# A change to a kernel

A Trainium2 kernel in raw Bass. Each change is traced through the code before it is run; then its result is given, and at the end why.

## The inputs

From the reference program:

~~~python
D_MODEL = 1024
BATCH = 1
SEQ = 512
DEPTH = 1
HEAD_DIM = 64
NSA_HEADS = 8
NSA_KV = 2
SWA_HEADS = 8
SWA_KV = 1
CMP_STRIDE = 16
CMP_LEN = 2 * CMP_STRIDE
CMP_HIDDEN = 256
SEL_LEN = 64
SEL_TOPN = 16
SEL_LOCAL = 2
NSA_WINDOW = 512
SWA_WINDOW = 128
Q_BLOCK = 128
D_FF = 2816
ROPE_THETA = 10000.0
RMS_EPS = 1e-6
FFN_HALF = 0.5
NEG_INF = -1e30
FORCE = 1e9
NSA_Q_W = NSA_HEADS * HEAD_DIM
NSA_KV_W = NSA_KV * HEAD_DIM
NSA_GATE_W = 3 * NSA_HEADS
SWA_Q_W = SWA_HEADS * HEAD_DIM
SWA_KV_W = SWA_KV * HEAD_DIM
IN_WIDTHS = (NSA_Q_W, NSA_KV_W, NSA_KV_W, NSA_KV_W, NSA_KV_W, NSA_KV_W, NSA_KV_W, NSA_GATE_W,
             SWA_Q_W, SWA_KV_W, SWA_KV_W, D_MODEL, D_MODEL)
MIX_WIDTH = D_MODEL
HG_WIDTH = MIX_WIDTH // 2
HG_HEADS = 4
HG_DK = HG_WIDTH // HG_HEADS
HG_CHUNK = 64
S5_WIDTH = MIX_WIDTH - HG_WIDTH
S5_GROUP = 16
S5_GROUPS = S5_WIDTH // S5_GROUP
S5_STATE = 64
IN_WIDTH = 4 * HG_WIDTH + S5_WIDTH
PEER_HEADS = 8
PEER_NKEYS = 128
PEER_TOPK = 16
PEER_QDIM = 256
def setup_inputs(seed=0):
    out = dict(first_inputs(seed))
    for name, value in second_inputs(seed + 1).items():
        if name != "x":
            out[name + "_2"] = value
    return out
def setup_inputs(seed=0):
    import zlib
    import numpy as np
    out = dict(_drawn_inputs(seed))
    spreads = {}
    factors = {'norm_ffn1': 5.092,
     'norm_mix': 8.0,
     'cmp_pe_k': 8.0,
     'cmp_pe_v': 10.223,
     'swa_sinks': 42.266,
     'norm_ffn2': 5.856,
     'ada_b_2': 5.795,
     'norm_mix_w_2': 8.0,
     'norm_ffn_w_2': 49.72,
     'hg_lower_bounds_2': 8.0,
     'hg_gnorm_w_2': 24.949,
     's5_a_re_2': 64.0,
     's5_a_im_2': 26.144,
     's5_log_dt_2': 31.584,
     's5_b_re_2': 35.992,
     's5_b_im_2': 34.72,
     's5_c_re_2': 37.264,
     's5_c_im_2': 32.512,
     's5_glu_w_2': 6.06,
     's5_glu_b_2': 64.0,
     'final_norm_w_2': 8.407}
    for name, (base, spread) in spreads.items():
        noise = np.random.default_rng([zlib.crc32(name.encode()), seed]).standard_normal(out[name].shape)
        drawn = base * np.exp(spread * noise) if base else spread * noise
        out[name] = jnp.asarray(drawn.astype(out[name].dtype))
    for name, factor in factors.items():
        out[name] = (out[name] * factor).astype(out[name].dtype)
    return out
~~~

## The kernel

This version passes the check below. Parts that the changes do not touch are left out, as marked.

~~~python
from contextlib import ExitStack
import numpy as np
import concourse.bass as bass
from concourse import mybir
F32 = mybir.dt.float32
F32R = mybir.dt.float32r
I32 = mybir.dt.int32
BF16 = mybir.dt.bfloat16
U32 = mybir.dt.uint32
ALU = mybir.AluOpType
ACT = mybir.ActivationFunctionType
AX = mybir.AxisListType
P = 128
T = 512
D = 1024
KD = D // P
FF = 2816
KF = FF // P
HD = 64
QT = T // P
CMP = 31
# ... lines 22 to 25 left out
BANKS = 8
SCALE = HD ** -0.5
TWO_PI = 2.0 * np.pi
Q0, KSL, KWN, SQ0, SK, KCA, KCB, VSL, VWN, SVG = 0, 4, 5, 6, 10, 11, 12, 13, 14, 15
ROPED = 11
PROJ = 16
# ... lines 32 to 41 left out
    def __init__(self, ctx, nc, name, base=0):
        self.sem = ctx.enter_context(nc.semaphore(name))
# ... lines 44 to 50 left out
        self.sem = ctx.enter_context(nc.semaphore(name))
        self.n = 0
    def then(self, eng, ins):
        self.n += 1
        ins.then_inc(self.sem, 1)
        eng.wait_ge(self.sem, self.n)
# ... lines 57 to 60 left out
        self.nc, self.ctx, self.dram = nc, ctx, dram
# ... lines 62 to 68 left out
        self.ident = self.sbuf("ident", [P, P])
# ... lines 70 to 72 left out
        self.ps = ctx.enter_context(nc.psum_tensor("ps", [P, BANKS, T], F32))
        self.dve_steps = Steps(ctx, nc, "dve_steps")
# ... lines 75 to 88 left out
    def sbuf(self, name, shape, dtype=F32, ctx=None):
        self.names[name] = self.names.get(name, 0) + 1
        if self.names[name] > 1:
            name = f"{name}_{self.names[name]}"
        return (ctx or self.ctx).enter_context(self.nc.sbuf_tensor(name, shape, dtype))
# ... lines 94 to 96 left out
        at, n = VEC[name]
# ... lines 98 to 102 left out
class Stream:
# ... lines 104 to 108 left out
        for _, groups in chunks:
# ... lines 110 to 152 left out
    def multiply(self, pe):
        k = self.k
        with pe.Fori(0, self.iters) as i:
            seen = [0] * BANKS
            for j, (_, groups) in enumerate(self.chunks):
                p = j % PARTS
                pe.wait_ge(k.low_ready[p].sem, i * (self.n // PARTS) + k.low_ready[p].at(j // PARTS + 1))
                for bank, out, parts, opens, closes, before in groups:
                    if opens:
                        pe.wait_ge(k.emptied[bank].sem, i * self.opened[bank] + k.emptied[bank].at(seen[bank]))
# ... lines 163 to 186 left out
    per = -(-kin // KD)
# ... lines 188 to 194 left out
def split_tiles(k, name, source, to, at=0):
    nc = k.nc
    tiles = source.shape[1]
    with ExitStack() as tmp:
        rounded = Signal(tmp, nc, f"{name}_rounded")
        with nc.Block() as block:
            @block.scalar
            def _(act):
                for t in range(tiles):
                    act.activation(to.high[:, at + t], source[:, t], ACT.Copy).then_inc(rounded.sem, 1)
            @block.vector
            def _(dve):
                for t in range(tiles):
                    dve.wait_ge(rounded.sem, t + 1)
                    dve.tensor_tensor(to.low[:, at + t], source[:, t], to.high[:, at + t].bitcast(F32), ALU.subtract)
# ... lines 210 to 214 left out
        def _(sp):
            sp.dma_start(k.h[:], h_in).then_inc(k.first_ready.sem, 16)
            sp.dma_start(k.vecs[:], k.dram["vecs"]).then_inc(k.first_ready.sem, 16)
            sp.wait_ge(k.first_ready.sem, 32)
        @block.tensor
        def _(pe):
            for p in range(PARTS):
                pe.sem_inc(k.used[p].sem, 1)
        @block.vector
        def _(dve):
            dve.memset(k.ones[:], 1.0)
            for b in range(BANKS):
                dve.sem_inc(k.emptied[b].sem, 1)
        @block.gpsimd
        def _(pool):
            for p in range(PARTS):
                pool.sem_inc(k.low_ready[p].sem, 2)
            k.pool_steps.then(pool, pool.memset(k.ident[:], 0.0))
            k.pool_steps.then(pool, pool.affine_select(out=k.ident[:], in_=k.ident[:], compare_op=ALU.not_equal,
                                                       fill=1.0, base=0, pattern=[[-1, P]], channel_multiplier=1))
def norm(k, gain, out, shift=None, plain=None):
    nc = k.nc
    with ExitStack() as tmp:
        sq = k.sbuf("norm_squares", [P, KD, T], ctx=tmp)
        scaled = sq if plain is None else plain
        with nc.Block() as block:
            @block.scalar
            def _(act):
# ... lines 243 to 246 left out
                if plain is None:
                    for t in range(KD):
                        act.wait_ge(k.scaled_ready.sem, k.scaled_ready.at(t + 1))
                        act.activation(out.high[:, t], sq[:, t], ACT.Copy).then_inc(k.rounded_ready.sem, 1)
            @block.tensor
            def _(pe):
                for t in range(KD):
                    pe.wait_ge(k.squares_ready.sem, k.squares_ready.at(t + 1))
                    mm = pe.matmul(k.ps[:, 0], k.ones[:], sq[:, t], start=t == 0, stop=t == KD - 1)
                mm.then_inc(k.sumsq_ready.sem, 1)
            @block.vector
            def _(dve):
# ... lines 259 to 265 left out
                for t in range(KD):
                    ins = dve.scalar_tensor_tensor(scaled[:, t], k.h[:, t], gain[:, t:t + 1], k.rs[:],
                                                   ALU.mult, ALU.mult)
                    if shift is not None:
                        k.dve_steps.then(dve, ins)
                        ins = dve.tensor_scalar(scaled[:, t], scaled[:, t], shift[:, t:t + 1], None, ALU.add)
                    ins.then_inc(k.scaled_ready.sem, 1)
# ... lines 273 to 284 left out
    per = -(-kin // KD)
    with k.nc.Block() as block:
        @block.sync
        def _(sp):
            stream.load(sp)
        @block.gpsimd
        def _(pool):
            stream.split_low(pool)
        @block.scalar
        def _(act):
            stream.scalar(act)
        @block.tensor
        def _(pe):
            stream.multiply(pe)
        @block.vector
        def _(dve):
            with dve.Fori(0, stream.iters) as i:
                for t in range(4):
                    stream.wait_products(dve, i, t * per + per - 1)
                    by = scale if isinstance(scale, float) else scale[:, bass.ds(i * 4 + t, 1)]
                    dve.scalar_tensor_tensor(one(k.h, i * 4 + t), k.ps[:, t], by, one(k.h, i * 4 + t),
                                             ALU.mult, ALU.add).then_inc(k.emptied[t].sem, 1)
    stream.finish()
def ffn(k, name, gain, sig):
    nc = k.nc
    norm(k, gain, k.u)
    with ExitStack() as ctx:
# ... lines 312 to 316 left out
        with nc.Block() as block:
            @block.sync
            def _(sp):
                stream.load(sp)
            @block.gpsimd
            def _(pool):
                stream.split_low(pool)
            @block.tensor
            def _(pe):
                stream.multiply(pe)
# ... lines 327 to 342 left out
            def _(dve):
                with dve.Fori(0, stream.iters) as i:
                    for t in range(2):
# ... lines 346 to 354 left out
                        dve.tensor_tensor(one(hid.low, i * 2 + t), product[:, t], one(hid.high, i * 2 + t).bitcast(F32),
                                          ALU.subtract).then_inc(low_ready[t].sem, 1)
# ... lines 357 to 367 left out
    step = lambda ins: k.dve_steps.then(dve, ins)
# ... lines 369 to 379 left out
def copy_tiles(k, weights, tiles, dst, moving, sigmoid=False):
    stream = plain_stream(k, weights, tiles, 4, KD, moving)
    with k.nc.Block() as block:
        @block.sync
        def _(sp):
            stream.load(sp)
        @block.gpsimd
        def _(pool):
            stream.split_low(pool)
        @block.tensor
        def _(pe):
            stream.multiply(pe)
        if sigmoid:
            @block.scalar
            def _(act):
                def epilogue(i, j):
                    stream.wait_products(act, i, j)
                    act.activation(one(dst, i * 4 + j), k.ps[:, j], ACT.Sigmoid).then_inc(k.emptied[j].sem, 1)
                stream.scalar(act, epilogue)
        else:
            @block.scalar
            def _(act):
                stream.scalar(act)
            @block.vector
            def _(dve):
                with dve.Fori(0, stream.iters) as i:
                    for t in range(4):
                        stream.wait_products(dve, i, t)
                        dve.tensor_copy(one(dst, i * 4 + t), k.ps[:, t]).then_inc(k.emptied[t].sem, 1)
    stream.finish()
def rope_tables(k, c, ctx):
    nc = k.nc
    with ExitStack() as tmp:
# ... lines 413 to 417 left out
        with nc.Block() as block:
            @block.sync
            def _(sp):
                sp.dma_start(raw[:], k.dram["positions"].to_broadcast((P, T))).then_inc(loads.sem, 16)
            @block.vector
            def _(dve):
                dve.wait_ge(loads.sem, 16)
                k.dve_steps.then(dve, dve.tensor_copy(posf[:], raw[:]))
                k.dve_steps.then(dve, dve.tensor_scalar(posf[:], posf[:], k.vec("freq"), None, ALU.mult))
                reduce_angle(k, dve, posf[:], turns[:], c.sin[:], c.cos[:])
                dve.sem_inc(reduced.sem, 1)
            @block.scalar
            def _(act):
                act.wait_ge(reduced.sem, 1)
                act.activation(c.sin[:], c.sin[:], ACT.Sin)
                act.activation(c.cos[:], c.cos[:], ACT.Sin)
            @block.gpsimd
            def _(pool):
# ... lines 436 to 446 left out
                pool.affine_select(out=c.causal[:], in_=c.causal[:], compare_op=ALU.is_ge, fill=NEG, base=0,
# ... lines 448 to 450 left out
                pool.affine_select(out=c.seen[:], in_=c.seen[:], compare_op=ALU.is_ge, fill=NEG, base=-31,
                                   pattern=[[P, QT], [-16, CMP]], channel_multiplier=1)
                pool.affine_select(out=c.some[:], in_=c.some[:], compare_op=ALU.is_ge, fill=0.0, base=-31,
                                   pattern=[[P, QT]], channel_multiplier=1)
def rope(k, c, proj):
    nc = k.nc
    with ExitStack() as tmp:
        part = k.sbuf("rope_part", [P, 2, T], ctx=tmp)
        turned = Signal(tmp, nc, "halves_turned")
        roped = Signal(tmp, nc, "tile_roped")
        with nc.Block() as block:
            @block.tensor
            def _(pe):
                for t in range(ROPED):
                    if t >= 2:
                        pe.wait_ge(roped.sem, t - 1)
                    pe.matmul(k.ps[:, t % 2], c.rot[:], proj[:, t], start=True, stop=True).then_inc(turned.sem, 1)
            @block.vector
            def _(dve):
                for t in range(ROPED):
                    dve.wait_ge(turned.sem, t + 1)
                    dve.tensor_tensor(part[:, 0], k.ps[:, t % 2], c.sin[:], ALU.mult)
                    k.dve_steps.then(dve, dve.tensor_tensor(part[:, 1], proj[:, t], c.cos[:], ALU.mult))
                    dve.tensor_tensor(proj[:, t], part[:, 0], part[:, 1], ALU.add).then_inc(roped.sem, 1)
                    dve.wait_ge(roped.sem, t + 1)
def compress(k, c, proj):
    nc = k.nc
    with ExitStack() as tmp:
# ... lines 479 to 481 left out
        blocks = k.sbuf("cmp_blocks", [P, 32, 2, CMP], ctx=tmp)
        hid = k.sbuf("cmp_hid", [P, 2, 2, 2 * CMP], ctx=tmp)
        part = k.sbuf("cmp_part", [P, 2, CMP], ctx=tmp)
        loads = Signal(tmp, nc, "cmp_loaded")
        made = Signal(tmp, nc, "cmp_blocks_made")
        first = Signal(tmp, nc, "cmp_first_done")
        act_done = Signal(tmp, nc, "cmp_hid_ready")
        second = Signal(tmp, nc, "cmp_second_done")
        copied = Signal(tmp, nc, "cmp_keys_copied")
        turned = Signal(tmp, nc, "cmp_keys_turned")
        with nc.Block() as block:
            @block.sync
            def _(sp):
                sp.dma_start(pe_k[:], k.dram["cmp_pe"]).then_inc(loads.sem, 16)
                sp.dma_start(w2[:], k.dram["cmp_w2"]).then_inc(loads.sem, 16)
                sp.dma_start(w1[:], k.dram["cmp_w1"]).then_inc(loads.sem, 16)
            @block.tensor
            def _(pe):
                pe.wait_ge(loads.sem, 48)
                pe.wait_ge(made.sem, 4)
                for kv in range(2):
                    rows = slice(HD * kv, HD * (kv + 1))
                    for t in range(2):
                        for l in range(32):
                            mm = pe.matmul(k.ps[:, 2 * kv + t, 0:2 * CMP], w1[rows, l, t * P:(t + 1) * P],
                                           blocks[rows, l].rearrange("p g c -> p (g c)"),
                                           start=l == 0, stop=l == 31)
                        mm.then_inc(first.sem, 1)
                pe.wait_ge(act_done.sem, 4)
                for t in range(2):
                    mm = pe.matmul(k.ps[:, 4, 0:2 * CMP], w2[:, t, 0:P], hid[:, 0, t], start=t == 0, stop=t == 1)
                mm.then_inc(second.sem, 1)
                for g in range(2):
                    for t in range(2):
                        mm = pe.matmul(k.ps[0:CMP, 5, g * HD:(g + 1) * HD], hid[:, 1, t, g * CMP:(g + 1) * CMP],
                                       w2[:, t, P:P + HD], start=t == 0, stop=t == 1)
                mm.then_inc(second.sem, 1)
                pe.wait_ge(copied.sem, 2)
                pe.matmul(k.ps[:, 6, 0:CMP], c.rot[:], c.kcmp[:], start=True, stop=True).then_inc(turned.sem, 1)
            @block.scalar
            def _(act):
                for n in range(4):
                    act.wait_ge(first.sem, n + 1)
                    act.activation(hid[:, n // 2, n % 2], k.ps[:, n, 0:2 * CMP], ACT.Gelu_apprx_tanh)\
                       .then_inc(act_done.sem, 1)
            @block.vector
            def _(dve):
                dve.wait_ge(loads.sem, 48)
                for g in range(2):
                    strides = proj[:, KCA + g].rearrange("p (c l) -> p l c", l=16)
                    for half in range(2):
                        pos = pe_k[:, half * 16:(half + 1) * 16].unsqueeze(2).to_broadcast((P, 16, CMP))
                        dve.tensor_tensor(blocks[:, half * 16:(half + 1) * 16, g], strides[:, :, half:half + CMP],
                                          pos, ALU.add).then_inc(made.sem, 1)
                dve.wait_ge(second.sem, 2)
                for g in range(2):
                    rows = slice(HD * g, HD * (g + 1))
                    dve.tensor_copy(c.kcmp[rows], k.ps[rows, 4, g * CMP:(g + 1) * CMP]).then_inc(copied.sem, 1)
                dve.tensor_copy(c.vcmp[0:CMP], k.ps[0:CMP, 5, 0:P])
                dve.wait_ge(turned.sem, 1)
                last = slice(31, T, 16)
                dve.tensor_tensor(part[:, 0], k.ps[:, 6, 0:CMP], c.sin[:, last], ALU.mult)
                k.dve_steps.then(dve, dve.tensor_tensor(part[:, 1], c.kcmp[:], c.cos[:, last], ALU.mult))
                dve.tensor_tensor(c.kcmp[:], part[:, 0], part[:, 1], ALU.add)
def token_major(k, name, sources, dst):
    nc = k.nc
    n_banks = -(-len(sources) // 4)
    with ExitStack() as tmp:
        turned = Signal(tmp, nc, f"{name}_turned")
        copied = Signal(tmp, nc, f"{name}_copied")
        with nc.Block() as block:
            @block.tensor
            def _(pe):
                for b in range(n_banks):
                    if b >= BANKS:
                        pe.wait_ge(copied.sem, b - BANKS + 1)
                    for n in range(4 * b, min(4 * b + 4, len(sources))):
                        tr = pe.transpose(k.ps[:, b % BANKS, (n % 4) * P:(n % 4 + 1) * P], sources[n], k.ident[:])
                    tr.then_inc(turned.sem, 1)
            @block.vector
            def _(dve):
                for b in range(n_banks):
                    dve.wait_ge(turned.sem, b + 1)
# ... lines 565 to 581 stand in the diff
        turned = Signal(tmp, nc, "nsa_turned")
        copied_a = Signal(tmp, nc, "nsa_copied_by_act")
# ... lines 584 to 591 stand in the diff
                def score(n):
                    qt, j, g = units[n]
                    rows, keys = slice(HD * g, HD * (g + 1)), (qt + 1) * P
                    q = proj[rows, Q0 + j, qt * P:(qt + 1) * P]
# ... lines 596 to 652 stand in the diff
                    qt, b = units[n][0], n % 2
# ... lines 654 to 690 stand in the diff
    with ExitStack() as tmp:
        probs = k.sbuf("swa_probs", [P, 2, 2 * P], ctx=tmp)
        keyed = k.sbuf("swa_keyed", [P, 2, 2, P], ctx=tmp)
        peak = k.sbuf("swa_peak", [P, 2], ctx=tmp)
        sums = k.sbuf("swa_sums", [P, 2, 2], ctx=tmp)
        share = k.sbuf("swa_share", [P, 1], ctx=tmp)
        scored = Signal(tmp, nc, "swa_scored")
        peaked = Signal(tmp, nc, "swa_peaked")
        exped = Signal(tmp, nc, "swa_exped")
        turned = Signal(tmp, nc, "swa_turned")
        copied = Signal(tmp, nc, "swa_copied")
        mixed = Signal(tmp, nc, "swa_mixed")
        summed = Signal(tmp, nc, "swa_summed")
        with nc.Block() as block:
            @block.tensor
            def _(pe):
                def score(n):
                    qt, j, g = units[n]
                    rows, lo = slice(HD * g, HD * (g + 1)), max(qt - 1, 0) * P
                    if n >= 2:
                        pe.wait_ge(exped.sem, n - 1)
                    pe.matmul(k.ps[:, n % 2, 0:(qt + 1) * P - lo], proj[rows, SQ0 + j, qt * P:(qt + 1) * P],
                              proj[rows, SK, lo:(qt + 1) * P], start=True, stop=True).then_inc(scored.sem, 1)
                score(0)
                for n, (qt, j, g) in enumerate(units):
                    b, blocks = n % 2, min(qt, 1) + 1
                    if n + 1 < len(units):
                        score(n + 1)
                    pe.wait_ge(exped.sem, n + 1)
                    if n >= 2:
                        pe.wait_ge(copied.sem, n - 1)
                    for m in range(blocks):
                        tr = pe.transpose(k.ps[:, 2 + b, m * P:(m + 1) * P], probs[:, b, m * P:(m + 1) * P], k.ident[:])
                    tr.then_inc(turned.sem, 1)
                    pe.wait_ge(copied.sem, n + 1)
                    if n >= 2:
                        pe.wait_ge(summed.sem, n - 1)
                    for m in range(blocks):
                        mm = pe.matmul(k.ps[:, 4 + b, 0:HD], keyed[:, b, m], vtok[:, 2, qt - blocks + 1 + m, 0:HD],
                                       start=m == 0, stop=m == blocks - 1)
                    mm.then_inc(mixed.sem, 1)
            @block.scalar
            def _(act):
                for n, (qt, j, g) in enumerate(units):
                    b, head, width = n % 2, 4 * g + j, (min(qt, 1) + 1) * P
                    act.wait_ge(peaked.sem, n + 1)
                    if n >= 2:
                        act.wait_ge(turned.sem, n - 1)
                        act.wait_ge(summed.sem, n - 1)
                    act.activation(probs[:, b, 0:width], k.ps[:, b, 0:width], ACT.Exp, bias=peak[:, b:b + 1],
                                   scale=SCALE, accum_out=sums[:, b, 0:1])
                    act.activation(sums[:, b, 1:2], k.vec("sinks")[:, head:head + 1], ACT.Exp,
                                   bias=peak[:, b:b + 1]).then_inc(exped.sem, 1)
                    act.wait_ge(turned.sem, n + 1)
                    if n >= 2:
                        act.wait_ge(mixed.sem, n - 1)
                    act.activation(keyed[:, b, 0:width // P], k.ps[:, 2 + b, 0:width].rearrange("p (a n) -> p a n", n=P),
                                   ACT.Copy).then_inc(copied.sem, 1)
            @block.vector
            def _(dve):
                def peaks(n):
                    qt, j, g = units[n]
                    b, head, blocks = n % 2, 4 * g + j, min(qt, 1) + 1
                    dve.wait_ge(scored.sem, n + 1)
                    if blocks == 2:
                        dve.tensor_tensor(k.ps[:, b, 0:P], k.ps[:, b, 0:P], c.before[:], ALU.add)
                    own = k.ps[:, b, (blocks - 1) * P:blocks * P]
                    k.dve_steps.then(dve, dve.tensor_tensor(own, own, c.causal[:], ALU.add))
                    if n >= 2:
                        dve.wait_ge(exped.sem, n - 1)
                    k.dve_steps.then(dve, dve.tensor_reduce(peak[:, b:b + 1], k.ps[:, b, 0:blocks * P], AX.X, ALU.max))
                    k.dve_steps.then(dve, dve.scalar_tensor_tensor(peak[:, b:b + 1], peak[:, b:b + 1], SCALE,
                                                                   k.vec("sinks")[:, head:head + 1], ALU.mult, ALU.max))
                    dve.tensor_scalar(peak[:, b:b + 1], peak[:, b:b + 1], -1.0, None, ALU.mult)\
                       .then_inc(peaked.sem, 1)
                peaks(0)
                for n, (qt, j, g) in enumerate(units):
                    b, head = n % 2, 4 * g + j
                    if n + 1 < len(units):
                        peaks(n + 1)
                    dve.wait_ge(mixed.sem, n + 1)
                    k.dve_steps.then(dve, dve.tensor_tensor(share[:], sums[:, b, 0:1], sums[:, b, 1:2], ALU.add))
                    k.dve_steps.then(dve, dve.reciprocal(share[:], share[:]))
                    dve.tensor_scalar(o[:, qt, HD * head:HD * (head + 1)], k.ps[:, 4 + b, 0:HD], share[:], None,
                                      ALU.mult).then_inc(summed.sem, 1)
                    dve.wait_ge(summed.sem, n + 1)
def branches(k, weights, gates, o, merged):
# ... lines 778 to 784 left out
    with ExitStack() as tmp:
        part = k.sbuf("branch_part", [P, 2, T], ctx=tmp)
        added = Signal(tmp, nc, "branch_added")
        with nc.Block() as block:
            @block.sync
            def _(sp):
                stream.load(sp)
            @block.gpsimd
            def _(pool):
                stream.split_low(pool)
            @block.tensor
            def _(pe):
                stream.multiply(pe)
            @block.scalar
            def _(act):
                stream.scalar(act)
# ... lines 801 to 817 left out
def mixer1(k):
    nc = k.nc
    norm(k, k.vec("norm_mix"), k.u)
    with ExitStack() as ctx:
        c = Mixer1()
        o_t = k.sbuf("o_t", [P, KD, T], ctx=ctx)
        with ExitStack() as inner:
            proj = k.sbuf("proj", [P, PROJ, T], ctx=inner)
# ... lines 826 to 838 left out
            vtok = k.sbuf("vtok", [P, 3, QT, P], ctx=inner)
# ... lines 840 to 855 left out
CHUNK = 16
NCH = T // CHUNK
# ... lines 858 to 860 left out
def modulation(k):
    nc = k.nc
    with ExitStack() as tmp:
# ... lines 864 to 868 left out
        with nc.Block() as block:
# ... lines 870 to 879 left out
            def _(act):
                act.activation(cond[:], k.vec("c_2"), ACT.Silu).then_inc(ready.sem, 1)
            @block.tensor
            def _(pe):
                pe.wait_ge(ready.sem, 1)
                with pe.Fori(0, iters) as i:
                    for s in range(SLOTS):
                        pe.wait_ge(k.loaded[s].sem, i * 16 + k.loaded[s].at(16))
                        pe.wait_ge(added[s].sem, i + 1)
                        for x in range(KD):
                            mm = pe.matmul(k.ps[:, s, 0:1], k.ring[:, s, x * P:(x + 1) * P], cond[:, x:x + 1],
                                           start=x == 0, stop=x == KD - 1)
                        mm.then_inc(read[s].sem, 1)
# ... lines 893 to 907 left out
        def _(dve):
            dve.scalar_tensor_tensor(out, scale, 1.0, k.vec(name), ALU.add, ALU.mult)
def hgrn(k, proj, out):
# ... lines 911 to 913 left out
    heads = lambda ap: ap.rearrange("p h (c j) -> p h c j", j=CHUNK)
    with ExitStack() as outer:
# ... lines 916 to 919 left out
        with ExitStack() as tmp:
# ... lines 921 to 923 left out
            with nc.Block() as block:
                @block.scalar
                def _(act):
                    act.activation(q, q, ACT.Silu).then_inc(sig_ready.sem, 1)
                    act.activation(proj[:, G:G + 4], proj[:, G:G + 4], ACT.Silu).then_inc(sig_ready.sem, 1)
                    act.activation(f[:], proj[:, F:F + 4], ACT.Sigmoid).then_inc(sig_ready.sem, 1)
                    act.wait_ge(lb_ready.sem, 1)
                    act.activation(lb[:, 0:2], lb[:, 0:2], ACT.Exp).then_inc(sig_ready.sem, 1)
                @block.vector
                def _(dve):
# ... lines 934 to 936 left out
                    dve.tensor_tensor(lb[:, 1], k.vec("lb1"), lb[:, 2], ALU.subtract).then_inc(lb_ready.sem, 1)
# ... lines 938 to 942 left out
                    for h in range(HEADS2):
                        ins = dve.tensor_scalar(f[:, h], f[:, h], lb[:, 1, h:h + 1], lb[:, 0, h:h + 1],
# ... lines 945 to 955 left out
def hgrn_within(k, lanes, heads, q, f, key, v, out):
    nc = k.nc
    with ExitStack() as tmp:
# ... lines 959 to 963 left out
        scored = Signal(tmp, nc, "hg_lag_scored")
        with nc.Block() as block:
            @block.gpsimd
            def _(pool):
                fl = lanes(f)
                for lag in range(1, CHUNK):
                    if lag == 1:
                        ins = pool.tensor_tensor(qf[:, :, 1:], lanes(q)[:, :, 1:], fl[:, :, 1:], ALU.mult)
                    else:
                        pool.wait_ge(decayed.sem, lag - 1)
                        pool.wait_ge(paired.sem, lag)
                        ins = pool.tensor_tensor(qf[:, :, lag:], qf[:, :, lag:], fl[:, :, 1:CHUNK - lag + 1], ALU.mult)
                    ins.then_inc(decayed.sem, 1)
            @block.tensor
            def _(pe):
                for lag in range(CHUNK):
                    w = (CHUNK - lag) * NCH
                    pe.wait_ge(paired.sem, lag + 1)
                    for h in range(HEADS2):
                        mm = pe.matmul(k.ps[:, 4 * (lag % 2) + h, 0:w], k.ones[:],
                                       qk[:, lag % 2, h * w:(h + 1) * w], start=True, stop=True)
                    mm.then_inc(scored.sem, 1)
            @block.vector
            def _(dve):
                kl = lanes(key)
                def pairs(lag):
# ... lines 990 to 993 left out
                    if lag >= 2:
                        dve.wait_ge(scored.sem, lag - 1)
# ... lines 996 to 998 left out
                for lag in range(CHUNK):
# ... lines 1000 to 1002 left out
                    dve.wait_ge(scored.sem, lag + 1)
                    score = k.ps[:, 4 * (lag % 2):4 * (lag % 2) + 4, 0:NCH * w].rearrange("p h (c j) -> p h c j", j=w)
# ... lines 1005 to 1011 left out
def hgrn_across(k, lanes, q, f, key, start, v, out):
    nc = k.nc
    per = T // (HEADS2 * CHUNK)
    with ExitStack() as tmp:
        rest = k.sbuf("hg_rest", [P, HEADS2, T], ctx=tmp)
        ktok = k.sbuf("hg_ktok", [CHUNK, 2, HEADS2 * P], ctx=tmp)
        vtok = k.sbuf("hg_vtok", [CHUNK, 2, HEADS2 * P], ctx=tmp)
        state = k.sbuf("hg_state", [P, 2, HEADS2, P], ctx=tmp)
        prepared = Signal(tmp, nc, "hg_prepared")
        turned = Signal(tmp, nc, "hg_turned")
        copied = Signal(tmp, nc, "hg_copied")
# ... lines 1023 to 1026 left out
        with nc.Block() as block:
            @block.tensor
            def _(pe):
                def turn(c):
                    if c >= 2:
                        pe.wait_ge(copied.sem, c - 1)
                    own = slice(c * CHUNK, (c + 1) * CHUNK)
                    for h in range(HEADS2):
                        pe.transpose(k.ps[0:CHUNK, c % 2, h * P:(h + 1) * P], key[:, h, own], k.ident[:])
                        tr = pe.transpose(k.ps[0:CHUNK, 2 + c % 2, h * P:(h + 1) * P], v[:, h, own], k.ident[:])
                    tr.then_inc(turned.sem, 1)
                def outer(c):
                    pe.wait_ge(copied.sem, c + 1)
# ... lines 1040 to 1044 left out
                    mm.then_inc(multiplied.sem, 1)
# ... lines 1046 to 1049 left out
                for c in range(NCH - 1):
# ... lines 1051 to 1062 left out
                    mm.then_inc(read.sem, 1)
            @block.scalar
            def _(act):
                for c in range(NCH - 1):
                    act.wait_ge(turned.sem, c + 1)
                    if c >= 2:
                        act.wait_ge(multiplied.sem, c - 1)
                    act.activation(ktok[:, c % 2], k.ps[0:CHUNK, c % 2], ACT.Copy)
                    act.activation(vtok[:, c % 2], k.ps[0:CHUNK, 2 + c % 2], ACT.Copy).then_inc(copied.sem, 1)
# ... lines 1072 to 1107 left out
        summed = Signal(tmp, nc, "hg_squares_summed")
# ... lines 1109 to 1112 left out
            def _(act):
                act.activation(sq[:], out, ACT.Square).then_inc(squared.sem, 1)
                act.wait_ge(mean.sem, 1)
                act.activation(sq[:], sq[:], ACT.Sqrt).then_inc(root.sem, 1)
            @block.tensor
            def _(pe):
                pe.wait_ge(squared.sem, 1)
                for h in range(HEADS2):
                    mm = pe.matmul(k.ps[:, h], k.ones[:], sq[:, h], start=True, stop=True)
                mm.then_inc(summed.sem, 1)
# ... lines 1123 to 1134 left out
    of = src.rearrange("p (a r) n -> p a r n", r=4)
# ... lines 1136 to 1158 left out
                def _(sp):
                    for n, name in enumerate(("b_re", "b_im", "c_re", "c_im")):
                        sp.dma_start(load[:, n], k.dram["s5_" + name]).then_inc(loads.sem, 16)
# ... lines 1162 to 1343 left out
            def _(sp):
                sp.dma_start(w[:], k.dram["glu_w"]).then_inc(loads.sem, 16)
            @block.scalar
            def _(act):
                for m in range(4):
                    act.activation(y[:, m], y[:, m], ACT.Gelu).then_inc(acted.sem, 1)
                for m in range(4):
                    act.wait_ge(product.sem, m + 1)
                    act.activation(out[:, m], k.ps[:, m], ACT.Sigmoid, bias=k.vec("glu_b")[:, m:m + 1])\
                       .then_inc(gated.sem, 1)
# ... lines 1354 to 1362 left out
            def _(dve):
                for m in range(4):
                    dve.wait_ge(gated.sem, m + 1)
                    dve.tensor_tensor(out[:, m], out[:, m], y[:, m], ALU.mult)
# ... lines 1367 to 1380 left out
PH = 8
# ... lines 1382 to 1386 left out
    step = lambda ins: k.dve_steps.then(dve, ins)
# ... lines 1388 to 1396 left out
        keys = k.sbuf("peer_keys", [P, 2, P], ctx=ctx)
# ... lines 1398 to 1413 left out
        scored = Signal(ctx, nc, "peer_scored")
        ranked = Signal(ctx, nc, "peer_ranked")
        shifted = Signal(ctx, nc, "peer_shifted")
        exped = Signal(ctx, nc, "peer_exped")
        with nc.Block() as block:
            @block.sync
            def _(sp):
                sp.dma_start(keys[:], k.dram["peer_keys"]).then_inc(loads.sem, 16)
            @block.gpsimd
            def _(pool):
                pool.iota(count[:], pattern=[[1, TOPK]], base=0, channel_multiplier=0,
                          allow_small_or_imprecise_dtypes=True).then_inc(counted.sem, 1)
# ... lines 1426 to 1438 left out
            def _(act):
                for qt in range(QT):
                    act.wait_ge(shifted.sem, qt + 1)
                    gate = chosen[:, qt, 2]
                    act.activation(gate, gate, ACT.Exp).then_inc(exped.sem, 1)
# ... lines 1444 to 1483 left out
TOK = T // I1
# ... lines 1485 to 1498 left out
            def _(pool):
                pool.iota(iota[:], pattern=[[1, P]], base=0, channel_multiplier=0,
                          allow_small_or_imprecise_dtypes=True).then_inc(counted.sem, 1)
# ... lines 1502 to 1514 left out
    rows_ready, hot_ready, cols_ready, rest_ready, product, copied = sig
    iters = T // (2 * TOK)
    with ExitStack() as tmp:
        rows = k.sbuf("hot_i2", [P, 2, P, TOK], BF16, tmp)
# ... lines 1519 to 1525 left out
            def _(pool):
                with pool.Fori(0, iters) as i:
                    for b in range(2):
                        pool.wait_ge(hot_ready[b].sem, i + hot_ready[b].at(1))
                        gated(pool, b, 2, bass.ds(i * (2 * TOK) + b * TOK, TOK)).then_inc(rest_ready[b].sem, 1)
# ... lines 1531 to 1588 left out
            def _(sp):
                stream.load(sp)
            @block.gpsimd
            def _(pool):
                stream.split_low(pool)
            @block.tensor
            def _(pe):
                stream.multiply(pe)
# ... lines 1597 to 1662 left out
        def _(sp):
            sp.dma_start(k.dram["y"], y[:]).then_inc(stored.sem, 16)
            sp.wait_ge(stored.sem, 16)
# ... lines 1666 to 1693 left out
    head = lambda base, a: r(base + HD * a, base + HD * (a + 1))
    tiles = [np.r_[head(nq, j), head(nq, 4 + j)] for j in range(4)]
# ... lines 1696 to 1707 left out
        gate, up = tiles8(first(f"ffn{n}_gate")), tiles8(first(f"ffn{n}_up"))
# ... lines 1709 to 1712 left out
    tiles = tiles8(w)
# ... lines 1714 to 1724 left out
    tiles = tiles8(first("w_in_2"))
# ... lines 1726 to 1762 left out
~~~

## The check

Each version is built for the chip and then run in the instruction-level simulator with its race detector on. The run must end, and the outputs must be finite and agree with the reference within bounds. A version can fail by a data race, a semaphore race, a deadlock, NaN or inf, wrong values, a read of memory that it has not written, or a refusal by the build. The simulator fills memory that was never written with NaN and refuses most reads of bytes that still belong to an earlier tile.

## Change 1, to the kernel above

~~~diff
--- before.py
+++ after.py
@@ -565,17 +565,87 @@
                     for n in range(4 * b, min(4 * b + 4, len(sources))):
                         ins = dve.tensor_copy(dst[n], k.ps[:, b % BANKS, (n % 4) * P:(n % 4 + 1) * P])
                     ins.then_inc(copied.sem, 1)
+def nsa_compressed(k, c, proj, sigm, o):
+    nc = k.nc
+    heads = 8
+    with ExitStack() as tmp:
+        probs = k.sbuf("cmp_probs", [P, QT, heads, CMP], ctx=tmp)
+        keyed = k.sbuf("cmp_keyed", [CMP, QT * heads, P], ctx=tmp)
+        peak = k.sbuf("cmp_peak", [P, QT, heads], ctx=tmp)
+        share = k.sbuf("cmp_share", [P, QT, heads], ctx=tmp)
+        scored = Signal(tmp, nc, "cmp_scored")
+        shifted = Signal(tmp, nc, "cmp_shifted")
+        exped = Signal(tmp, nc, "cmp_exped")
+        weighed = Signal(tmp, nc, "cmp_weighed")
+        turned = Signal(tmp, nc, "cmp_turned")
+        copied_a = Signal(tmp, nc, "cmp_copied_by_act")
+        copied_v = Signal(tmp, nc, "cmp_copied_by_dve")
+        mixed = Signal(tmp, nc, "cmp_mixed")
+        group = lambda h: slice(HD * (h // 4), HD * (h // 4 + 1))
+        four = lambda n: k.ps[0:CMP, n].rearrange("p (h q) -> p h q", h=4)
+        with nc.Block() as block:
+            @block.tensor
+            def _(pe):
+                for qt in range(QT):
+                    for h in range(heads):
+                        mm = pe.matmul(k.ps[:, qt, h * CMP:(h + 1) * CMP], proj[group(h), Q0 + h % 4, qt * P:(qt + 1) * P],
+                                       c.kcmp[group(h)], start=True, stop=True)
+                mm.then_inc(scored.sem, 1)
+                pe.wait_ge(weighed.sem, 1)
+                for n in range(2 * QT):
+                    for h in range(4):
+                        tr = pe.transpose(four(n)[:, h], probs[:, n // 2, 4 * (n % 2) + h], k.ident[:])
+                    tr.then_inc(turned.sem, 1)
+                for qt in range(QT):
+                    pe.wait_ge(copied_a.sem, qt + 1)
+                    pe.wait_ge(copied_v.sem, qt + 1)
+                    for h in range(heads):
+                        mm = pe.matmul(k.ps[:, qt, h * HD:(h + 1) * HD], keyed[:, qt * heads + h], c.vcmp[0:CMP, group(h)],
+                                       start=True, stop=True)
+                    mm.then_inc(mixed.sem, 1)
+            @block.scalar
+            def _(act):
+                act.wait_ge(shifted.sem, 1)
+                act.activation(probs[:], probs[:], ACT.Exp, scale=SCALE).then_inc(exped.sem, 1)
+                for qt in range(QT):
+                    act.wait_ge(turned.sem, 2 * qt + 1)
+                    act.activation(keyed[:, qt * heads:qt * heads + 4], four(2 * qt), ACT.Copy).then_inc(copied_a.sem, 1)
+            @block.vector
+            def _(dve):
+                step = lambda ins: k.dve_steps.then(dve, ins)
+                every = lambda small: small[:].unsqueeze(3).to_broadcast((P, QT, heads, CMP))
+                dve.wait_ge(scored.sem, 1)
+                step(dve.tensor_tensor(probs[:], k.ps[:, 0:QT, 0:heads * CMP].rearrange("p q (h n) -> p q h n", h=heads),
+                                       c.seen[:].unsqueeze(2).to_broadcast((P, QT, heads, CMP)), ALU.add))
+                step(dve.tensor_reduce(peak[:], probs[:], AX.X, ALU.max))
+                dve.tensor_tensor(probs[:], probs[:], every(peak), ALU.subtract).then_inc(shifted.sem, 1)
+                dve.wait_ge(exped.sem, 1)
+                step(dve.tensor_reduce(share[:], probs[:], AX.X, ALU.add))
+                step(dve.reciprocal(share[:], share[:]))
+                step(dve.tensor_tensor(share[:], share[:], sigm[:, :, 0:heads], ALU.mult))
+                step(dve.tensor_tensor(share[:], share[:], c.some[:].unsqueeze(2).to_broadcast((P, QT, heads)), ALU.mult))
+                dve.tensor_tensor(probs[:], probs[:], every(share), ALU.mult).then_inc(weighed.sem, 1)
+                for qt in range(QT):
+                    dve.wait_ge(turned.sem, 2 * qt + 2)
+                    dve.tensor_copy(keyed[:, qt * heads + 4:(qt + 1) * heads], four(2 * qt + 1)).then_inc(copied_v.sem, 1)
+                for qt in range(QT):
+                    dve.wait_ge(mixed.sem, qt + 1)
+                    dve.tensor_copy(o[:, qt], k.ps[:, qt])
 def nsa(k, c, proj, vtok, o):
     nc = k.nc
     units = [(qt, j, g) for qt in range(QT) for j in range(4) for g in range(2)]
     with ExitStack() as tmp:
-        probs = k.sbuf("nsa_probs", [P, 2, 3, T], ctx=tmp)
-        keyed = k.sbuf("nsa_keyed", [P, 2, 9, P], ctx=tmp)
-        peak = k.sbuf("nsa_peak", [P, 2, 3], ctx=tmp)
-        sums = k.sbuf("nsa_sums", [P, 2, 3], ctx=tmp)
-        share = k.sbuf("nsa_share", [P, 3], ctx=tmp)
         sigm = k.sbuf("nsa_gates", [P, QT, 24], ctx=tmp)
-        gates_ready = Signal(tmp, nc, "nsa_gates_ready")
+        with nc.Block() as block:
+            @block.scalar
+            def _(act):
+                act.activation(sigm[:], vtok[:, 2, :, HD:HD + 24], ACT.Sigmoid)
+        nsa_compressed(k, c, proj, sigm, o)
+        probs = k.sbuf("nsa_probs", [P, 2, 2, T], ctx=tmp)
+        keyed = k.sbuf("nsa_keyed", [P, 2, 8, P], ctx=tmp)
+        peak = k.sbuf("nsa_peak", [P, 2, 2], ctx=tmp)
+        sums = k.sbuf("nsa_sums", [P, 3, 2], ctx=tmp)
+        share = k.sbuf("nsa_share", [P, 2], ctx=tmp)
         scored = Signal(tmp, nc, "nsa_scored")
         peaked = Signal(tmp, nc, "nsa_peaked")
         exped = Signal(tmp, nc, "nsa_exped")
@@ -584,8 +654,6 @@
         copied_v = Signal(tmp, nc, "nsa_copied_by_dve")
         mixed = Signal(tmp, nc, "nsa_mixed")
         summed = Signal(tmp, nc, "nsa_summed")
-        cmp_scores = lambda b: k.ps[:, 6 + b, 3 * HD:3 * HD + CMP]
-        cmp_turned = lambda b: k.ps[0:CMP, 6 + b, 2 * P:3 * P]
         with nc.Block() as block:
             @block.tensor
             def _(pe):
@@ -596,57 +664,56 @@
                     b = n % 2
                     if n >= 2:
                         pe.wait_ge(exped.sem, n - 1)
-                        pe.wait_ge(summed.sem, n - 1)
                     pe.matmul(k.ps[:, 2 * b, 0:keys], q, proj[rows, KSL, 0:keys], start=True, stop=True)
-                    pe.matmul(k.ps[:, 2 * b + 1, 0:keys], q, proj[rows, KWN, 0:keys], start=True, stop=True)
-                    pe.matmul(cmp_scores(b), q, c.kcmp[rows], start=True, stop=True).then_inc(scored.sem, 1)
+                    pe.matmul(k.ps[:, 2 * b + 1, 0:keys], q, proj[rows, KWN, 0:keys], start=True, stop=True)\
+                      .then_inc(scored.sem, 1)
                 score(0)
+                score(1)
                 for n, (qt, j, g) in enumerate(units):
                     b = n % 2
-                    if n + 1 < len(units):
-                        score(n + 1)
                     pe.wait_ge(exped.sem, n + 1)
                     if n >= 1:
                         pe.wait_ge(copied_a.sem, n)
                         pe.wait_ge(copied_v.sem, n)
                     for kind in range(2):
                         for kb in range(qt + 1):
-                            pe.transpose(k.ps[:, 4 + kind, kb * P:(kb + 1) * P],
-                                         probs[:, b, kind, kb * P:(kb + 1) * P], k.ident[:])
-                    pe.transpose(cmp_turned(b), probs[:, b, 2, 0:CMP], k.ident[:]).then_inc(turned.sem, 1)
-                    pe.wait_ge(copied_a.sem, n + 1)
-                    pe.wait_ge(copied_v.sem, n + 1)
-                    for kind in range(2):
+                            tr = pe.transpose(k.ps[:, 4 + kind, kb * P:(kb + 1) * P],
+                                              probs[:, b, kind, kb * P:(kb + 1) * P], k.ident[:])
+                        tr.then_inc(turned.sem, 1)
+                    if n + 2 < len(units):
+                        score(n + 2)
+                    if n >= 2:
+                        pe.wait_ge(summed.sem, n - 1)
+                    for kind, copied in enumerate((copied_a, copied_v)):
+                        pe.wait_ge(copied.sem, n + 1)
                         for kb in range(qt + 1):
-                            pe.matmul(k.ps[:, 6 + b, kind * HD:(kind + 1) * HD], keyed[:, b, 4 * kind + kb],
-                                      vtok[:, kind, kb, HD * g:HD * (g + 1)], start=kb == 0, stop=kb == qt)
-                    pe.matmul(k.ps[:, 6 + b, 2 * HD:3 * HD], keyed[0:CMP, b, 8], c.vcmp[0:CMP, HD * g:HD * (g + 1)],
-                              start=True, stop=True).then_inc(mixed.sem, 1)
+                            mm = pe.matmul(k.ps[:, 6 + b, kind * HD:(kind + 1) * HD], keyed[:, b, 4 * kind + kb],
+                                           vtok[:, kind, kb, HD * g:HD * (g + 1)], start=kb == 0, stop=kb == qt)
+                    mm.then_inc(mixed.sem, 1)
             @block.scalar
             def _(act):
-                act.activation(sigm[:], vtok[:, 2, :, HD:HD + 24], ACT.Sigmoid).then_inc(gates_ready.sem, 1)
                 def weigh(n):
                     b, keys = n % 2, (units[n][0] + 1) * P
                     act.wait_ge(peaked.sem, n + 1)
                     if n >= 2:
-                        act.wait_ge(turned.sem, n - 1)
-                        act.wait_ge(summed.sem, n - 1)
-                    for kind, scores in ((0, k.ps[:, 2 * b, 0:keys]), (1, k.ps[:, 2 * b + 1, 0:keys]), (2, cmp_scores(b))):
-                        ins = act.activation(probs[:, b, kind, 0:scores.shape[1]], scores, ACT.Exp,
+                        act.wait_ge(turned.sem, 2 * (n - 1))
+                    if n >= 3:
+                        act.wait_ge(summed.sem, n - 2)
+                    for kind in range(2):
+                        ins = act.activation(probs[:, b, kind, 0:keys], k.ps[:, 2 * b + kind, 0:keys], ACT.Exp,
                                              bias=peak[:, b, kind:kind + 1], scale=SCALE,
-                                             accum_out=sums[:, b, kind:kind + 1])
+                                             accum_out=sums[:, n % 3, kind:kind + 1])
                     ins.then_inc(exped.sem, 1)
                 weigh(0)
                 for n, (qt, j, g) in enumerate(units):
-                    b, keys = n % 2, (qt + 1) * P
+                    b = n % 2
+                    act.wait_ge(turned.sem, 2 * n + 1)
+                    if n >= 2:
+                        act.wait_ge(mixed.sem, n - 1)
+                    act.activation(keyed[:, b, 0:qt + 1], k.ps[:, 4, 0:(qt + 1) * P].rearrange("p (a n) -> p a n", n=P),
+                                   ACT.Copy).then_inc(copied_a.sem, 1)
                     if n + 1 < len(units):
                         weigh(n + 1)
-                    act.wait_ge(turned.sem, n + 1)
-                    if n >= 2:
-                        act.wait_ge(mixed.sem, n - 1)
-                    act.activation(keyed[:, b, 0:qt + 1], k.ps[:, 4, 0:keys].rearrange("p (a n) -> p a n", n=P),
-                                   ACT.Copy)
-                    act.activation(keyed[0:CMP, b, 8], cmp_turned(b), ACT.Copy).then_inc(copied_a.sem, 1)
             @block.vector
             def _(dve):
                 def peaks(n):
@@ -654,37 +721,39 @@
                     own, keys = slice(qt * P, (qt + 1) * P), (qt + 1) * P
                     dve.wait_ge(scored.sem, n + 1)
                     both = k.ps[:, 2 * b:2 * b + 2, own]
-                    dve.tensor_tensor(both, both, c.causal[:].unsqueeze(1).to_broadcast((P, 2, P)), ALU.add)
-                    k.dve_steps.then(dve, dve.tensor_tensor(cmp_scores(b), cmp_scores(b), c.seen[:, qt], ALU.add))
+                    k.dve_steps.then(dve, dve.tensor_tensor(both, both, c.causal[:].unsqueeze(1).to_broadcast((P, 2, P)),
+                                                            ALU.add))
                     if n >= 2:
                         dve.wait_ge(exped.sem, n - 1)
-                    dve.tensor_reduce(peak[:, b, 0:2], k.ps[:, 2 * b:2 * b + 2, 0:keys], AX.X, ALU.max)
-                    k.dve_steps.then(dve, dve.tensor_reduce(peak[:, b, 2:3], cmp_scores(b), AX.X, ALU.max))
+                    k.dve_steps.then(dve, dve.tensor_reduce(peak[:, b], k.ps[:, 2 * b:2 * b + 2, 0:keys], AX.X, ALU.max))
                     dve.tensor_scalar(peak[:, b], peak[:, b], -SCALE, None, ALU.mult).then_inc(peaked.sem, 1)
+                def finish(n):
+                    qt, j, g = units[n]
+                    b, head = n % 2, 4 * g + j
+                    k.dve_steps.then(dve, dve.reciprocal(share[:], sums[:, n % 3]))
+                    gate = sigm[:, qt].rearrange("p (b h) -> p b h", b=3)
+                    k.dve_steps.then(dve, dve.tensor_tensor(share[:], share[:], gate[:, 1:3, head], ALU.mult))
+                    dve.wait_ge(mixed.sem, n + 1)
+                    mine = o[:, qt, HD * head:HD * (head + 1)]
+                    k.dve_steps.then(dve, dve.scalar_tensor_tensor(mine, k.ps[:, 6 + b, 0:HD], share[:, 0:1], mine,
+                                                                   ALU.mult, ALU.add))
+                    dve.scalar_tensor_tensor(mine, k.ps[:, 6 + b, HD:2 * HD], share[:, 1:2], mine,
+                                             ALU.mult, ALU.add).then_inc(summed.sem, 1)
+                    dve.wait_ge(summed.sem, n + 1)
                 peaks(0)
-                dve.wait_ge(gates_ready.sem, 1)
+                peaks(1)
                 for n, (qt, j, g) in enumerate(units):
-                    b, head = n % 2, 4 * g + j
-                    if n + 1 < len(units):
-                        peaks(n + 1)
-                    dve.wait_ge(turned.sem, n + 1)
+                    b = n % 2
+                    dve.wait_ge(turned.sem, 2 * n + 2)
                     if n >= 2:
                         dve.wait_ge(mixed.sem, n - 1)
                     dve.tensor_copy(keyed[:, b, 4:5 + qt], k.ps[:, 5, 0:(qt + 1) * P].rearrange("p (a n) -> p a n", n=P))\
                        .then_inc(copied_v.sem, 1)
-                    k.dve_steps.then(dve, dve.reciprocal(share[:], sums[:, b]))
-                    gate = sigm[:, qt].rearrange("p (b h) -> p b h", b=3)
-                    k.dve_steps.then(dve, dve.tensor_tensor(share[:, 0:2], share[:, 0:2], gate[:, 1:3, head], ALU.mult))
-                    k.dve_steps.then(dve, dve.scalar_tensor_tensor(share[:, 2:3], share[:, 2:3], c.some[:, qt:qt + 1],
-                                                                   gate[:, 0:1, head], ALU.mult, ALU.mult))
-                    dve.wait_ge(mixed.sem, n + 1)
-                    mine = o[:, qt, HD * head:HD * (head + 1)]
-                    k.dve_steps.then(dve, dve.tensor_scalar(mine, k.ps[:, 6 + b, 0:HD], share[:, 0:1], None, ALU.mult))
-                    k.dve_steps.then(dve, dve.scalar_tensor_tensor(mine, k.ps[:, 6 + b, HD:2 * HD], share[:, 1:2], mine,
-                                                                   ALU.mult, ALU.add))
-                    dve.scalar_tensor_tensor(mine, k.ps[:, 6 + b, 2 * HD:3 * HD], share[:, 2:3], mine,
-                                             ALU.mult, ALU.add).then_inc(summed.sem, 1)
-                    dve.wait_ge(summed.sem, n + 1)
+                    if n + 2 < len(units):
+                        peaks(n + 2)
+                    if n >= 1:
+                        finish(n - 1)
+                finish(len(units) - 1)
 def swa(k, c, proj, vtok, o):
     nc = k.nc
     units = [(qt, j, g) for qt in range(QT) for j in range(4) for g in range(2)]
~~~

### Trace

1. The diff, in order.
- New `nsa_compressed`: SBUF `cmp_probs` [P,4,8,31], `cmp_keyed` [31,32,P], `cmp_peak`, `cmp_share`; eight signals; banks 0-7; it writes `o`.
- `nsa` head: gates get their own block, `nsa_compressed` is called, `probs`, `keyed`, `peak` and `share` lose a kind, and `sums` has three slots.
- `cmp_scores` and `cmp_turned` go away (banks 6 and 7).
- Tensor: `score` loses the `summed` wait and runs two units ahead; `turned` now counts two per unit; mixing waits on each copy separately.
- Scalar: the `turned` thresholds become `2 * (n - 1)` and `2 * n + 1`, `sums[:, n % 3]` is used, and the copy comes before `weigh(n + 1)`.
- Vector: `peaks` runs two ahead, and `finish(n - 1)` is delayed and accumulates into `o`.

2. Space and names. Per partition `nsa_compressed` takes 3968 + 16384 + 128 + 128 = 20608 bytes. The old `probs` and `keyed` took 12288 + 9216 = 21504. The later phase takes 8192 + 8192. The `ExitStack` inside `nsa_compressed` frees its buffers before the later ones are allocated, so the peak does not grow. `sbuf` renames repeated names, and the new signal names do not repeat those printed in `compress`.

3. Gates. `act.activation(sigm[:], vtok[:, 2, :, HD:HD + 24], ACT.Sigmoid)` stands in its own `nc.Block()`. `sigm` is read in later blocks, so the block end orders it, and `gates_ready` goes together with its only wait.

4. Compressed scores. For qt=0, h=0 the output is `ps[:, 0, 0:31]`; for h=7 it is 217:248; for qt=3 it is bank 3. The left operand is [64,128] and the right [64,31]. Query tile `Q0 + h % 4` with rows `h // 4` is head 4g+j, which equals h. Every matmul is a complete group with `start=True`, so the bank-wide clearing of bits destroys no partial sum.

5. Does the row change within a bank matter? h=3 uses partitions 0-63 and h=4 uses 64-127, both into bank qt. The Trainium skill's PSUM page says that writes from different row tiles into one bank × quadrant can collide, and that software must keep them apart. Nothing stands between these two matmuls except tensor queue order. The columns are disjoint (93:124 and 124:155), so no byte is written twice and the values do not depend on order. It is a real hardware exposure; whether the check models overlap of row tiles is not shown. It stays open.

6. Vector softmax. `wait_ge(scored.sem, 1)` follows the last of the 32 matmuls; tensor matmuls complete in program order by the skill. The add reads [P,4,8,31], with `c.seen` [P,4,31] broadcast over heads: three free dimensions and one PSUM input. The reduce gives [P,4,8] and is stepped. The subtraction increments `shifted`, Exp waits for it, and the next reduce waits for `exped`. Each read of `share` after its write has a step between.

7. Fully masked rows. For t<31 all 31 entries are masked, the subtraction of their maximum leaves finite entries with a zero among them, and the sum is at least 1. The reciprocal is finite, and `c.some` of 0 zeroes the share. For other rows masked entries are far below the maximum and exponentiate to zero. Scaling after the subtraction equals the old scale and bias. `sigm[:, :, 0:heads]` is the old `gate[:, 0:1, head]`.

8. Transposes. `wait_ge(weighed.sem, 1)` covers the final `probs` and the earlier reads of banks 0-3. n=0 holds qt 0 heads 0-3 in bank 0; n=1 heads 4-7 in bank 1; n=7 qt 3 heads 4-7 in bank 7. Scalar qt=2 waits turned 5, bank 4, and fills keyed 16:20. Vector waits 6, bank 5, and fills 20:24. Each [31,128] block is written and later read on partitions 0-30 only.

9. Can mixing overwrite an unread transpose? Bank 0 at qt=0 needs `copied_a` 1, and scalar has read it. Bank 1 at qt=1 was read by vector at `copied_v` 1. Bank 2 was read at `copied_a` 2, required count 3. Bank 3 was read at `copied_v` 2, required count 4. Meanwhile the copies read banks 4-7. Vector copies bank qt to `o` only after mixed qt+1, while tensor works on another bank. The output is 8·64=512 columns, one full bank. The declaration of `o` is left out; the printed use reaches column 512 at head 7.

10. Main loop, scores. `score(0)` and `score(1)` fill banks 0,1 and 2,3. `score(2)` waits exped 1: Exp of unit 0 has read banks 0,1, and `peaks(0)` precedes it through `peaked`. At n=29 `score(31)` waits exped 30, which is unit 29, the last user of its banks. The removed `summed` wait was needed in `score` only for the compressed scores it wrote into bank 6+b, which no longer exist. Since g and b both equal n%2, these banks keep one row group.

11. `turned`. After unit n it holds 2n+2. Scalar waits 2n+1 and reads bank 4; vector waits 2n+2 and reads bank 5. `weigh(m)` waits 2(m-1), exactly all transposes through m-2, the last reader of its probs slot. For m=2 that is 2, for m=31 it is 60.

12. Three-slot sums. `weigh(3)` rewrites slot 0 after summed 1, which is `finish(0)`. `weigh(31)` rewrites slot 1 after summed 29, which is `finish(28)`, and 28%3=1. For reading, `finish(0)` follows `peaks(2)`'s exped 1 wait. At n=31 no `peaks` runs, but turned 64 follows tensor's exped 32 wait, so slots 0 and 1 are ready for `finish(30)` and `finish(31)`.

13. Is there a cycle? Trip 0: Exp 0, transposes 0, copies a1 and v1, `score(2)`, `weigh(1)`, mix 0. Trip 1: exped 2 lets transposes 1 run; vector copies v2, runs `peaks(3)` on scored 4, then `finish(0)` on mixed 1. Trip 2: `weigh(3)` needs summed 1 and peaked 4, both from vector trip 1. In the middle, mix 15 needs summed 14 from `finish(13)` in vector trip 14, which needs mixed 14, issued earlier. At the end `finish(31)` needs mixed 32, which needs summed 30 from `finish(29)` in trip 30. Every edge points backward.

14. Buffer reuse. `keyed[:, b]` is rewritten after mixed n-1, which is mix n-2. Banks 4 and 5 are rewritten after both copies reach n. Bank 6+b is rewritten after summed n-1. In mixing, kind 0's group is closed before kind 1's `start=True`; columns 0:64 keep their data. `finish(n-1)` reads the other of banks 6 and 7 than mix n writes. `peaks(m)` writes `peak[:, b]` after exped m-1, and its negation follows a stepped reduce.

15. Accumulation in `o`. The gated compressed result is there from the previous block. The first `scalar_tensor_tensor` adds kind 0 and is stepped, the second adds kind 1, and `wait_ge(summed.sem, n + 1)` closes the use of `share`. The gates are `gate[:, 1:3, head]`, as before.

16. Weighing. Semaphore counts, bank reuse and values all close. The riskiest new access is the three-slot `sums` with delayed `finish`, closed by `act.wait_ge(summed.sem, n - 2)`. What stays open is step 5, the change of row group inside one bank: a data race would be reported there first if the check models it. The forecast is a pass.

Verdict before the run: it passes the check (chance of passing: 80 in 100).

### Result

The version failed with a data race.

~~~text
PsumBankConflict: PSUM bank conflict (core 0): PE WRITE(ps) and the earlier PE WRITE(ps) both use PSUM bank 0, partitions 0-31, and nothing orders them: the earlier instruction is PE instruction #2146 and engine PE is only synchronized with PE instructions through #2142. PSUM collision: two Tensor Engine matmuls from different row tiles (stationary operands at SBUF partitions 0 and 64, tiling mode 64x128) write the same PSUM bank quadrant (partitions 0-127 and 0-127) without ordering. The PE array runs different row tiles of one tiling mode concurrently; on trn2 this is NRT error 1004 (PSUM_COLLISION) at 4 or more fp32 columns per matmul and silently wrong sums at 1-2 columns.
Prior Instruction I-2041 :  PE Matmult out=[dt.float32@ps_set+93:[[4096, 128], [1, 31]]] in=[dt.float32@kcmp_set:[[31, 64], [1, 31]], dt.float32@proj_set+1536:[[8192, 64], [1, 128]]] start_tensor_calc=True stop_tensor_calc=True tile_size=(64, 128) tile_position=(0, 0) 
Current Instruction I-2042 :  PE Matmult out=[dt.float32@ps_set+124:[[4096, 128], [1, 31]]] in=[dt.float32@kcmp_set+1984:[[31, 64], [1, 31]], dt.float32@proj_set+524288:[[8192, 64], [1, 128]]] start_tensor_calc=True stop_tensor_calc=True tile_size=(64, 128) tile_position=(64, 0) 
~~~

## Trying a fix

Step 5 found this fault. I-2041 is h=3 at qt=0 (`ps+93`, row tile 0) and I-2042 is h=4 (`ps+124`, row tile 64), both in bank 0. A repair must give each row group its own banks, for all four query tiles.

~~~diff
--- before.py
+++ after.py
@@ -587,9 +587,11 @@
             @block.tensor
             def _(pe):
-                for qt in range(QT):
-                    for h in range(heads):
-                        mm = pe.matmul(k.ps[:, qt, h * CMP:(h + 1) * CMP], proj[group(h), Q0 + h % 4, qt * P:(qt + 1) * P],
-                                       c.kcmp[group(h)], start=True, stop=True)
-                mm.then_inc(scored.sem, 1)
+                for g in range(2):
+                    for qt in range(QT):
+                        for j in range(4):
+                            mm = pe.matmul(k.ps[:, QT * g + qt, j * CMP:(j + 1) * CMP],
+                                           proj[group(4 * g), Q0 + j, qt * P:(qt + 1) * P],
+                                           c.kcmp[group(4 * g)], start=True, stop=True)
+                    mm.then_inc(scored.sem, 1)
                 pe.wait_ge(weighed.sem, 1)
                 for n in range(2 * QT):
@@ -615,7 +617,9 @@
                 step = lambda ins: k.dve_steps.then(dve, ins)
                 every = lambda small: small[:].unsqueeze(3).to_broadcast((P, QT, heads, CMP))
-                dve.wait_ge(scored.sem, 1)
-                step(dve.tensor_tensor(probs[:], k.ps[:, 0:QT, 0:heads * CMP].rearrange("p q (h n) -> p q h n", h=heads),
-                                       c.seen[:].unsqueeze(2).to_broadcast((P, QT, heads, CMP)), ALU.add))
+                for g in range(2):
+                    dve.wait_ge(scored.sem, g + 1)
+                    step(dve.tensor_tensor(probs[:, :, 4 * g:4 * g + 4],
+                                           k.ps[:, QT * g:QT * (g + 1), 0:4 * CMP].rearrange("p q (h n) -> p q h n", h=4),
+                                           c.seen[:].unsqueeze(2).to_broadcast((P, QT, 4, CMP)), ALU.add))
                 step(dve.tensor_reduce(peak[:], probs[:], AX.X, ALU.max))
                 dve.tensor_tensor(probs[:], probs[:], every(peak), ALU.subtract).then_inc(shifted.sem, 1)
~~~

Rows 0-63 now write banks 0-3 and rows 64-127 write banks 4-7, so no bank takes both before `weighed`. Each group counts `scored` once, and each masked add reads only its own four banks. Both adds are stepped before the reduce, and `weighed` covers all eight banks before the transposes. The new risk is the sliced four-dimensional add; a later fault hidden by this stop, in mixing or the main loop, is the larger one. Chance of passing: 85 in 100.

The patched version passed the check.

The run confirms that separating the row groups by bank cures the fault; the patched version was not run on a chip. "A repair must give each row group its own banks" is too strong: a semaphore wait between the two groups in a bank would also order them. The message prints `ps_set+93`, not `ps+93`. The patch also splits one add into two stepped ones. The two hunks were tested only together.

## Why change 1 failed

The deciding rule is in the Trainium skill's PSUM page and in the message: different row tiles of one tiling mode may not write one bank × quadrant unordered, and queue order does not separate them. Before the change the compressed scores used bank `6 + b` with g equal to b.

A chip would be harmed too. The page and the message agree on error 1004 at 4 or more fp32 columns, and each matmul here writes 31.

The trace in hindsight. Step 5 found the exact pair and columns, then said "The columns are disjoint ... so no byte is written twice and the values do not depend on order" and left the check's rule open; step 16 forecast a pass anyway. The unit of collision is bank × quadrant, not bytes, and the forecast assumed without support that the race detector ignores it. The statement in step 16 that bank reuse closes is false for the same reason: banks 0-3 each took both row tiles with no wait between them. The printed code pointed the other way: `compress` uses `2 * kv + t`, so its two row groups have separate banks. The patched version likewise separates them, with `QT * g + qt`.

Step 9 also slipped. "Meanwhile the copies read banks 4-7" is false at qt=0: after one copy on each engine, banks 2 and 3 may still be unread. Mixing then writes only bank 0, so its conclusion stands.

To carry over. When matmuls of one tiling mode take their operands from different row tiles, such as those at partitions 0 and 64, and write the same quadrant of one PSUM bank, even in disjoint columns, look for a wait or an explicit drain between the last of one row tile and the first of the other. With neither, treat it as a collision, since neither queue order nor disjoint columns prevents it.
